# A change to a kernel

A Trainium2 kernel in Tile for eight cores. Each change is traced through the code before it is run; then its result is given, and at the end why.

## The inputs

From the reference program:

~~~python
D_MODEL = 2048
BATCH = 1
SEQ = 512
DEPTH = 2
GRID_W = 64
CTX_LEN = 256
EPS = 1e-6
CHUNK = 128
A_WIDTH = D_MODEL // 2
A_GROUPS = 8
A_GROUP_DIM = A_WIDTH // A_GROUPS
B_HEADS = 8
B_QK_DIM = 64
B_V_DIM = 2 * B_QK_DIM
B_QK_WIDTH = B_HEADS * 2 * B_QK_DIM
B_WIDTH = B_HEADS * B_V_DIM
Q_BLOCK = 128
ROPE_BASE = 10000.0
C_WIDTH = D_MODEL
C_CONV_W = 31
C_PAD = (C_CONV_W - 1) // 2
A_U_END = A_WIDTH
A_V_END = A_U_END + A_WIDTH
A_G_END = A_V_END + A_WIDTH
B_Q_END = A_G_END + B_QK_WIDTH
B_K_END = B_Q_END + B_QK_WIDTH
B_V_END = B_K_END + B_WIDTH
EVEN_IN = B_V_END + B_WIDTH
EVEN_MIX = A_WIDTH + B_WIDTH
ODD_IN = 3 * C_WIDTH
N_EVEN = (DEPTH + 1) // 2
N_ODD = DEPTH // 2
kernel_name = "hybrid_gmlp_diffattn_conformer_prefix_dit"
_first_inputs = setup_float32
~~~

The reference program's inputs, by name, type and shape, before any split over the cores:

~~~text
x: bfloat16 [1, 512, 2048]
c: bfloat16 [1, 2048]
ctx: bfloat16 [1, 256, 2048]
c_ctx: bfloat16 [2048]
e_norm_g: bfloat16 [1, 2048]
e_ada_w: bfloat16 [1, 2048, 6144]
e_ada_b: bfloat16 [1, 6144]
e_w_in: bfloat16 [1, 2048, 7168]
e_a_vnorm_g: bfloat16 [1, 1024]
e_a_ws: bfloat16 [1, 8, 128, 128]
e_a_bs: bfloat16 [1, 8, 128]
e_b_qnorm_g: bfloat16 [1, 64]
e_b_knorm_g: bfloat16 [1, 64]
e_b_lambda: bfloat16 [1, 4, 64]
e_b_onorm_g: bfloat16 [1, 128]
e_w_out: bfloat16 [1, 2048, 2048]
o_norm_g: bfloat16 [1, 2048]
o_ada_w: bfloat16 [1, 2048, 6144]
o_ada_b: bfloat16 [1, 6144]
o_w_in: bfloat16 [1, 2048, 6144]
o_dw_w: bfloat16 [1, 31, 2048]
o_dw_b: bfloat16 [1, 2048]
o_ln_g: bfloat16 [1, 2048]
o_ln_b: bfloat16 [1, 2048]
o_w_out: bfloat16 [1, 2048, 2048]
~~~

## The kernel

This version passes the check below. Parts that the changes do not touch are left out, as marked.

~~~python
import numpy as np
from concourse import bass, mybir
from concourse.bass_primitives import MemoryType
from concourse.libnrt import PhysicalAddress
from concourse.replica_groups import get_dma_mask_from_physical, logical_to_physical_core_id
AF = mybir.ActivationFunctionType
OP = mybir.AluOpType
AX = mybir.AxisListType
BF, F32, F16, I32 = mybir.dt.bfloat16, mybir.dt.float32, mybir.dt.float16, mybir.dt.int32
ALL = ("core_a", "core_b", "hbm")
ENG = {mybir.EngineType.PE, mybir.EngineType.Activation, mybir.EngineType.DVE, mybir.EngineType.Pool, mybir.EngineType.SP}
P = 128
# ... lines 13 to 37 left out
def kernel(tc, ins, outs):
    nc = tc.nc
    out = outs[0]
    V, S, T, G = nc.vector, nc.scalar, nc.tensor, nc.gpsimd
    sync = nc.sync
    with (
        tc.tile_pool(name="cst", bufs=1) as cst,
        tc.tile_pool(name="big", bufs=1) as big,
        tc.tile_pool(name="ex", bufs=1) as ex,
        tc.tile_pool(name="wk", bufs=2) as wk,
        tc.tile_pool(name="dr", bufs=1, space=MemoryType.DRAM) as dr,
        tc.psum_pool(name="ps", bufs=2) as ps,
    ):
        def psB(name):
            return ps.tile([P, 2, 512], F32, name=name, tag="B", bufs=2)
        def psS(name, dt=F32):
            n = 512 if dt == F32 else 1024
            return ps.tile([P, n], dt, name=name, tag="s", bufs=4)
# ... lines 56 to 115 left out
        wo0 = big.tile([P, 16, 256], BF, name="wo0")
# ... lines 117 to 136 left out
        def after(tile, c):
            sync.dma_start(out=gt_[:, c:c + 1], in_=tile[:, 0:1])
        a0m = [ex.tile([P, 4], F32, name=f"a0m{s}") for s in range(2)]
        a0g = [ex.tile([P, 8, 4], F32, name=f"a0g{s}") for s in range(2)]
        st0m = ex.tile([P, 4], F32, name="st0m")
        st0g = ex.tile([P, 8, 4], F32, name="st0g")
        yam = ex.tile([P, 512], BF, name="yam")
        yag = ex.tile([P, 8, 512], BF, name="yag")
        HS = (slice(0, 256), slice(256, 512))
        YS = (slice(0, 256), slice(256, 384), slice(384, 512))
        YQ = ((0, 1), (2,), (3,))
        ybm = [ex.tile([P, q.stop - q.start], BF, name=f"ybm{q.start}") for q in YS]
        ybt = ex.tile([P, 4096], BF, name="ybt")
        ybg = [ybt[:, 8 * q.start:8 * q.stop].rearrange("p (r f) -> p r f", r=8) for q in YS]
        st1m = ex.tile([P, 4], F32, name="st1m")
        st1g = ex.tile([P, 8, 4], F32, name="st1g")
        XN = (258, 256)
        x1m = [[ex.tile([P, XN[h]], BF, name=f"x1m{h}{j}") for j in range(2)] for h in range(2)]
        x1t_ = ex.tile([P, 16 * (XN[0] + XN[1])], BF, name="x1t_")
        x1o = (0, 16 * XN[0])
        x1g = [[x1t_[:, x1o[h] + 8 * XN[h] * j:x1o[h] + 8 * XN[h] * (j + 1)].rearrange("p (r f) -> p r f", r=8) for j in range(2)]
               for h in range(2)]
        st2m = ex.tile([P, 8], F32, name="st2m")
        st2g = ex.tile([P, 8, 8], F32, name="st2g")
        y2m_ = ex.tile([P, 1024], BF, name="y2m_")
        y2m = [y2m_[:, 256 * i:256 * i + 256] for i in range(4)]
        y2v = [yag[:].rearrange("p r f -> p (r f)").rearrange("p (i r f) -> p i r f", i=2, r=8),
               ybt[:].rearrange("p (i r f) -> p i r f", i=2, r=8)]
# ... lines 165 to 171 stand in the diff
                s = free_sems.pop()
                n = cc.remote_dma_broadcast_einops(dst, src[:], remote_sem=s, repeat="R p f -> S p R f")
                cc.wait_inc(s, n, acquire=[dst])
            def to_rank0(bufs):
                slots = [free_sems.pop() for _ in bufs]
                for arm in tc.SwitchCoreId([mybir.EngineType.Pool], n=512):
                    rank = arm.logical % 8
                    phys = [logical_to_physical_core_id(arm.logical - rank + r, arm.node_id_4) for r in range(8)]
                    masks = [get_dma_mask_from_physical(p, phys[0]) for p in phys]
                    if rank:
                        pa = PhysicalAddress.from_phys(phys[0], node_id=arm.node_id_4)
                        for b, s in zip(bufs, slots):
                            cc.remote_dma(b[:, rank], b[:, 0], remote_sem=s, pid=pa.pnc, routing_id=pa.rid, dma_engine_mask=masks[rank])
                    else:
                        n = sum(m.bit_count() for m in masks[1:])
                        for b, s in zip(bufs, slots):
                            cc.wait_inc(s, n, acquire=[b[:, 1:8]])
            def rsqrt(dst, src, shape, E=V):
                k = "v" if E is V else "g"
                h = wk.tile(shape, F32, name="rs_h", tag="rs_h" + k)
                ti = wk.tile(shape, I32, name="rs_i", tag="rs_i" + k)
                t = wk.tile(shape, F32, name="rs_t", tag="rs_t" + k)
                V.tensor_scalar(ti[:], src.bitcast(I32), 1, None, op0=OP.logical_shift_right)
                E.tensor_scalar(h[:], src, -0.5, None, op0=OP.mult)
                E.tensor_scalar(ti[:], ti[:], -1.0, 1597463007.0, op0=OP.mult, op1=OP.add)
                y = ti[:].bitcast(F32)
                for _ in range(2):
                    E.tensor_tensor(t[:], y, y, op=OP.mult)
                    E.tensor_tensor(t[:], t[:], h[:], op=OP.mult)
                    if E is V:
                        E.scalar_tensor_tensor(dst, t[:], 1.5, y, op0=OP.add, op1=OP.mult)
                    else:
                        E.tensor_scalar(t[:], t[:], 1.5, None, op0=OP.add)
                        E.tensor_tensor(dst, t[:], y, op=OP.mult)
                    y = dst
            idb = cst.tile([P, P], BF, name="idb")
            idh = cst.tile([P, P], F16, name="idh")
            V.tensor_copy(idb[:], idf[:])
# ... lines 210 to 212 left out
            G.memset(onesb[:], 1.0)
            G.memset(onesf[:], 1.0)
            ssx = cst.tile([P, 6], F32, name="ssx")
            rx = cst.tile([P, 6], F32, name="rx")
            xT = big.tile([P, 16, 768], BF, name="xT", tag="hi")
            def x_T(i):
                for h in range(2):
                    pt = psS("pt", BF)
                    for k in range(8):
                        t = 8 * h + k
                        T.transpose(pt[:, k * P:(k + 1) * P], xr[i][:, t * P:(t + 1) * P], idb[:])
                    (S.copy if h == 0 else V.tensor_copy)(xT[:, 8 * h:8 * h + 8, i * P:(i + 1) * P],
                                                          pt[:].rearrange("p (t c) -> p t c", c=P))
            def x_stats(i):
                S.activation(wo0[:, 0:8, :].rearrange("p a b -> p (a b)"), xr[i], AF.Square, accum_out=ssx[:, i:i + 1])
            sac = cst.tile([32, P], F32, name="sac")
            S.activation(sac[:], sa[:], AF.Silu)
            pc = psS("pc")
# ... lines 231 to 233 left out
            pcv = pc[:, 0:32].rearrange("p (c t) -> p t c", c=2)
            V.tensor_copy(ch[:, :, 0:2], pcv)
            V.tensor_tensor(ch[:, :, 2:4], pcv, ch[:, :, 0:2], op=OP.subtract)
            def ada_mv(w, s, dst, first=True):
                for t in range(16):
                    for j in range(2):
                        T.matmul(dst[:, j * 4:j * 4 + 4], lhsT=w[:, s, t, j * P:(j + 1) * P], rhs=ch[:, t, :],
                                 start=(first and t == 0 and j == 0), stop=(t == 15), skip_group_check=True)
            pa = psS("pa")
            ada_mv(ada, 1, pa[:, 0:8])
            psm = psS("psm", BF)
            T.transpose(psm[:, 0:32], se[:], idb[0:32, 0:32])
            sm = cst.tile([P, P], F32, name="sm")
            V.tensor_copy(sm[:, 0:8], psm[:, 0:8])
            after(sm, 0)
            loads_main()
            mb = cst.tile([P, 4, 2], F32, name="mb")
            mg = cst.tile([P, 2, 2], F32, name="mg")
            V.tensor_scalar(mb[:, 0:2], sm[:, 4:6].unsqueeze(2).broadcast_to([P, 2, 2]), 1.0, None, op0=OP.add)
            V.tensor_copy(mg[:], sm[:, 0:2].unsqueeze(2).broadcast_to([P, 2, 2]))
            def ada_out(s, pa):
                pav = pa[:, 0:8].rearrange("p (j c) -> p j c", c=4)
                mv = a0m[s][:].rearrange("p (j c) -> p j c", c=2)
                mbs = mb[:, 2 * s:2 * s + 2]
                V.tensor_tensor(mbs, pav[:, :, 2:4], mbs, op=OP.add)
                V.tensor_tensor(mv, pav[:, :, 0:2], mbs, op=OP.add)
                if s == 0:
                    V.tensor_tensor(mv, mv, mg[:], op=OP.mult)
# ... lines 262 to 285 stand in the diff
                pb2 = psS("pb2")
                T.matmul(pb2[:, 0:P], lhsT=onesb[:], rhs=rb[:, 512:640], start=True, stop=True)
                S.copy(bc[:], pb[:])
                S.copy(bsb[:], pb2[:, 0:P])
                lamt = cst.tile([P, 2, 64], F32, name="lamt")
                lv = bc[:, 128:384].rearrange("p (a b d) -> p a b d", a=2, b=2)
                G.tensor_tensor(lamt[:], lv[:, :, 0, :], lv[:, :, 1, :], op=OP.mult)
                G.tensor_scalar(bc[:, 0:64], bc[:, 0:64], 0.125, None, op0=OP.mult)
                for g in range(2):
                    gb = bc[:, g * 64:g * 64 + 64]
                    G.tensor_tensor(cg[:, :, g, :], rope[:, :, 0, :], gb.unsqueeze(1).broadcast_to([P, 4, 64]), op=OP.mult)
                    gv_ = gb.rearrange("p (h r f) -> p h r f", h=2, r=2)
                    so = sg[:, :, g, :].rearrange("p i (h r f) -> p i h r f", h=2, r=2)
                    rs = rope[:, :, 1, :].rearrange("p i (h r f) -> p i h r f", h=2, r=2)
                    for r in range(2):
                        for h in range(2):
                            G.tensor_tensor(so[:, :, h, r, :], rs[:, :, h, r, :],
                                            gv_[:, h, 1 - r, :].unsqueeze(1).broadcast_to([P, 4, 16]), op=OP.mult)
                return lamt
            bc = cst.tile([P, 512], F32, name="bc")
            bsb = cst.tile([P, P], F32, name="bsb")
            cg = cst.tile([P, 4, 2, 64], F32, name="cg")
            sg = cst.tile([P, 4, 2, 64], F32, name="sg")
            nlam = cst.tile([P, 1], F32, name="nlam")
            lam2 = cst.tile([P, 2], F32, name="lam2")
            def lam_exp(lamt):
                V.tensor_reduce(lam2[:], lamt[:], axis=AX.X, op=OP.add)
                S.activation(lam2[:], lam2[:], AF.Exp)
                S.activation(sgd[0:32, :], sac[:, 0:1], AF.Silu)
            def lam_consts():
                V.tensor_tensor(nlam[:], lam2[:, 1:2], lam2[:, 0:1], op=OP.subtract)
                V.tensor_scalar(nlam[:], nlam[:], -LAMBDA_INIT, None, op0=OP.add)
            wring = x1t_[:, 0:4096].bitcast(F16)
            wcr = x1t_[:, 4096:8192].bitcast(F16)
            w0bh = w0b[:].bitcast(F16)
            inv = cst.tile([P, 6], F32, name="inv")
            qa = [psB("qa0"), psB("qa1")]
# ... lines 323 to 325 left out
            def a_of(t, c):
                r, j = t // 2, t % 2
                return a0g[0][:, r, j * 2 + c:j * 2 + c + 1]
            def wprime(t):
# ... lines 330 to 332 left out
                V.scalar_tensor_tensor(wl, w0a[:, t, 0:256], a_of(t, 0), wh[:, 0:256], op0=OP.mult, op1=OP.subtract)
                return wh, wl
            def wprime_c(t):
                o = (t % 4) * 384
                wh, wl = wcr[:, o:o + 256], wcr[:, o + 256:o + 384]
                S.activation(wh, w0a[:, t, 128:384], AF.Copy, scale=a_of(t, 1))
                V.scalar_tensor_tensor(wl, w0a[:, t, 128:256], a_of(t, 1), wh[:, 0:128], op0=OP.mult, op1=OP.subtract)
# ... lines 340 to 353 left out
            def sh_w(t, secs):
                for q in secs:
                    w = w0a[:, t, q * P:(q + 1) * P] if q < 4 else w0b[:, q - 4, t, :]
                    T.matmul(pw7[:, q * 4:q * 4 + 4], lhsT=w, rhs=sh4[:, t, :], start=(t == 0 and q == 0), stop=(t == 15),
                             skip_group_check=True)
            shc = cst.tile([P, 7, 2], F32, name="shc")
            shl = cst.tile([P, 7, 2], F32, name="shl")
            sh3p = cst.tile([P, 42 + 125], F16, name="sh3p")
            sh3 = sh3p[:, 0:42].rearrange("p (q c x) -> p q c x", c=2, x=3)
            shr = cst.tile([P, 9 * P], F16, name="shr")
            i3p = cst.tile([P, 18 + 125], F16, name="i3p")
            i3 = i3p[:, 0:18].rearrange("p (i x) -> p i x", x=3)
            ir = cst.tile([P, 6 * P], F16, name="ir")
            rwz = [cst.tile([P, 512], BF, name=f"rwz{z}") for z in range(2)]
            for z in (sh3p, shr, i3p, ir, *rwz):
                G.memset(z[:], 0.0)
            def split3(dst, col, pat):
                h, l = pat
                for x in h:
                    V.tensor_copy(dst(x), col)
                V.tensor_tensor(dst(l), col, dst(h[0]), op=OP.subtract)
            def sh_cols(q0, q1):
                pq = pw7[:, q0 * 4:q1 * 4].rearrange("p (s m c) -> p s m c", m=2, c=2)
                V.tensor_copy(shl[:, q0:q1], pq[:, :, 1, :])
                V.tensor_tensor(shc[:, q0:q1], pq[:, :, 0, :], shl[:, q0:q1], op=OP.add)
                split3(lambda x: sh3[:, q0:q1, :, x], shc[:, q0:q1], ((0, 2), 1))
            def sh_rows(secs, c0):
                pr = psS("psr", F16)
# ... lines 382 to 391 stand in the diff
                pr = psS("pir", F16)
                for i in range(6):
                    T.transpose(pr[:, i * P:(i + 1) * P], i3p[:, 3 * i:3 * i + P], idh[:])
                S.copy(ir[0:3, :], pr[0:3, 0:6 * P])
            def x_rexp():
                for lo, n, g, r0 in ((0, 4, 4, 0), (16, 2, 2, 4)):
                    v = rexp[:, lo:lo + n * g].rearrange("p (i g) -> p i g", g=g)
                    V.tensor_copy(v, rx[:, r0:r0 + n].unsqueeze(2).broadcast_to([P, n, g]))
                V.scalar_tensor_tensor(r2e[:], rexp[:], 1.0 / 64, rexp[:], op0=OP.mult, op1=OP.mult)
            def x_rstd_b():
                prx = bcast_rows_pe(dhr[0], "prx")
                S.copy(rxb[:], prx[:])
            rexp = cst.tile([P, 20], F32, name="rexp")
            r2e = cst.tile([P, 20], F32, name="r2e")
            rxb = wcr[:, 1536:2560].bitcast(F32)
            LAG = 4
            wp, wpc = {}, {}
            cx = psS("cx")
            pw7 = psS("pw7")
            wp[0] = wprime(0)
            x_T(0)
            sh4v = sh4[:].rearrange("p (r j) c -> p r j c", j=2)
            shg = a0g[1][:].rearrange("p r (j c) -> p r j c", c=2)
            for t in range(16 + LAG):
                if 4 <= t < 14:
                    wp[t + 2] = wprime(t + 2)
                u = t - LAG
                if 0 <= u < 14:
# ... lines 420 to 427 left out
                    wp[2] = wprime(2)
                    pass_x(0, (2,))
                    pass_x(1, (2,))
                    x_T(3)
                    wp[3] = wprime(3)
                    pass_x(2, (0, 1, 2))
                    for tt in range(3):
                        pass_x(tt, (3,))
                    wp[4] = wprime(4)
                    wpc[0] = wprime_c(0)
                    wp[5] = wprime(5)
                    wpc[1] = wprime_c(1)
                elif t < 3:
                    continue
                elif t < 16:
                    pass_x(t, (0, 1, 2, 3))
                if u >= 0:
                    pass_c(u)
                if t == 3:
                    x_T(4)
                    x_T(5)
                if t == 4:
                    pa2 = psS("pa2")
                    ada_mv(ada, 0, pa2[:, 0:8])
                    ada_out(1, pa2)
                if t == 6:
                    V.tensor_copy(sh4v[:, :, :, 0:2], shg)
                    V.tensor_tensor(sh4v[:, :, :, 2:4], shg, sh4v[:, :, :, 0:2], op=OP.subtract)
# ... lines 456 to 464 stand in the diff
                    x_rstd_pe()
                if t == 9:
                    lamt = bcast_consts()
                if t == 10:
                    lam_exp(lamt)
                if t == 14:
                    lam_consts()
                    pw = psS("pw", BF)
                    T.transpose(pw[:, 0:P], wsr[:], idb[:])
                    T.transpose(pw[:, P:2 * P], sb[:], idb[:])
                    wsT = cst.tile([P, P], BF, name="wsT")
                    S.copy(wsT[:], pw[:, 0:P])
                    S.copy(sm[:, 8:P], pw[:, P + 8:2 * P])
                if 6 <= t < 11:
                    for tt in range(3 * (t - 6), 3 * (t - 6) + (3 if t < 10 else 4)):
                        sh_w(tt, range(4))
                if t == 14:
                    pg = psS("pg")
                    ada_mv(ada, 2, pg[:, 0:8])
                    gt0 = cst.tile([P, 2], F32, name="gt0")
                    pgv = pg[:, 0:8].rearrange("p (j c) -> p j c", c=4)
# ... lines 486 to 492 stand in the diff
                if 11 <= t < 16:
                    for tt in range(3 * (t - 11), min(16, 3 * (t - 11) + (3 if t < 15 else 4))):
                        sh_w(tt, (5, 4, 6))
                        if tt % 2 == 0:
                            S.activation(w0bh[:, :, tt, :], w0b[:, :, tt, :], AF.Copy, scale=a_of(tt, 0))
                        else:
                            G.tensor_scalar(w0bh[:, :, tt, :], w0b[:, :, tt, :], a_of(tt, 0), None, op0=OP.mult)
                if t == 15:
                    for i in range(4):
                        T.matmul(acc(i), lhsT=ir[:, i * P:(i + 1) * P], rhs=shr[:, 0:512], start=False, stop=True)
            x_rexp()
            for i in range(2):
                T.matmul(cx[:, i * 256:(i + 1) * 256], lhsT=ir[:, (4 + i) * P:(5 + i) * P], rhs=shr[:, 512:768], start=False, stop=True,
                         skip_group_check=True)
            v16 = cst.tile([P, 6, P], F16, name="v16")
            gbg = wcr[:, 2560:3584].bitcast(F32).rearrange("p (i c) -> p i c", i=4)
            ssk = cst.tile([P, 20], F32, name="ssk")
            rk = cst.tile([P, 20], F32, name="rk")
            qn = {}
            def src_qk(i):
                if i < 4:
                    return acc(i)[:, 0:256].rearrange("p (g d) -> p g d", d=64), slice(i * 4, i * 4 + 4)
                j = i - 4
                return cx[:, j * 256:j * 256 + 128].rearrange("p (g d) -> p g d", d=64), slice(16 + 2 * j, 18 + 2 * j)
            def ev_sq(i):
                s, sl = src_qk(i)
                n = s.shape[1]
                sq = wk.tile([P, 4, 64], F32, name="sqk", tag="f1k", bufs=7)
                S.activation(sq[:, 0:n], s, AF.Square)
                V.tensor_reduce(ssk[:, sl], sq[:, 0:n], axis=AX.X, op=OP.add)
            def ev_rs(sl):
                V.tensor_tensor(ssk[:, sl], ssk[:, sl], r2e[:, sl], op=OP.mult)
                V.tensor_scalar(ssk[:, sl], ssk[:, sl], EPS, None, op0=OP.add)
                rsqrt(rk[:, sl], ssk[:, sl], [P, sl.stop - sl.start])
                V.tensor_tensor(rk[:, sl], rk[:, sl], rexp[:, sl], op=OP.mult)
            def ev_qn(i):
# ... lines 529 to 531 left out
                V.tensor_tensor(qn[i][:, 0:n], s, rk[:, sl].unsqueeze(2).broadcast_to([P, n, 64]), op=OP.mult)
            def ev_v(i):
                if i < 4:
                    S.activation(v16[:, i, :], acc(i)[:, 256:384], AF.Copy, scale=rx[:, i:i + 1])
                    S.activation(gbg[:, i, :], acc(i)[:, 384:512], AF.Silu, scale=rx[:, i:i + 1])
                else:
                    S.activation(v16[:, i, :], cx[:, (i - 4) * 256 + 128:(i - 4) * 256 + 256], AF.Copy, scale=rx[:, i:i + 1])
            tqs = {}
            def rope1(i):
                ev_qn(i)
                R = wk.tile([P, 4, 64], F32, name="R", tag="f1k", bufs=7)
                Bm = None
                if i < 4:
                    Bm = wk.tile([P, 4, 64], F32, name="Bm", tag="f1k", bufs=7)
                    for g in range(2):
# ... lines 547 to 549 left out
                        G.tensor_tensor(R[:, 2 * g:2 * g + 2], qn[i][:, 2 * g:2 * g + 2],
                                        cg[:, i, g].unsqueeze(1).broadcast_to([P, 2, 64]), op=OP.mult)
                        for r in range(2):
                            V.tensor_tensor(bv[:, :, :, r, :], qv[:, :, :, 1 - r, :],
                                            sv[:, :, r, :].unsqueeze(1).broadcast_to([P, 2, 2, 16]), op=OP.mult)
                else:
                    V.tensor_tensor(R[:, 2:4], qn[i][:, 0:2], bc[:, 64:128].unsqueeze(1).broadcast_to([P, 2, 64]), op=OP.mult)
                tqs[i] = (R, Bm)
            def rope2(i):
                R, Bm = tqs[i]
                tq = wk.tile([P, 640], F16, name="tq", tag="tq", bufs=2)
# ... lines 561 to 563 left out
                if i < 4:
                    V.tensor_tensor(R[:], R[:], Bm[:], op=OP.add)
                    V.tensor_copy(tv[:, :, 0:64], R[:])
                    V.tensor_tensor(tv[:, 0:2, 64:128], R[:, 0:2], tv[:, 0:2, 0:64], op=OP.subtract)
                else:
                    V.tensor_copy(tv[:, 0:2, 0:64], R[:, 2:4])
                G.tensor_copy(tv[:, kb:kb + 2, 64:128], tv[:, kb:kb + 2, 0:64])
                G.tensor_tensor(tq[:, 0:P].rearrange("p (g d) -> p g d", d=64), R[:, 2:4], tv[:, kb:kb + 2, 0:64], op=OP.subtract)
            def rope_pe(i, copy=S.copy):
                tq = tqs[i]
                pq = psS("pq", F16)
# ... lines 575 to 579 left out
                cs = slice(i * P, (i + 1) * P)
                if i < 4:
                    copy(QT[:, :, cs], pq[:, 0:256].rearrange("p (m c) -> p m c", m=2))
                copy(KT[:, :, cs], pq[:, 256:512].rearrange("p (m c) -> p m c", m=2))
                copy(KL[0:64, :, cs], pq[0:64, 512:768].rearrange("p (m c) -> p m c", m=2))
# ... lines 585 to 589 left out
            sync.dma_start(out=wo0[:], in_=ins["e_w_out"][0].rearrange("(t p) d -> p t d", p=P))
            w1 = big.tile([P, 3, 16, 256], BF, name="w1", tag="xr")
# ... lines 592 to 597 left out
            G.memset(att[64:P, 2560:4096], 0.0)
# ... lines 599 to 605 left out
            pv = psS("pv")
# ... lines 607 to 626 left out
            gsq = wk.tile([P, 4, P], F32, name="gsq", tag="f2k", bufs=4)
# ... lines 628 to 631 left out
            for i in range(4):
                S.activation(gv[:, i, :], pv[:, i * P:(i + 1) * P], AF.Gelu, scale=rx[:, i:i + 1])
            pu = psS("pu")
# ... lines 635 to 640 left out
            gather(st0g[:], st0m)
            after(st0m, 1)
            for s in (1, 0, 2):
                sync.dma_start(out=w1[:, s], in_=w1v[s][:, :, own])
            fill(pu, 4, 12, 16)
            pgl = psS("pgl")
# ... lines 647 to 655 left out
            um = wk.tile([P, 512], F32, name="um", tag="f2k", bufs=4)
# ... lines 657 to 663 left out
            sgg = wk.tile([P, 512], F32, name="sgg", tag="f2k", bufs=4)
# ... lines 665 to 667 left out
            G.tensor_scalar(smh[:], sm[:, 22:23], 0.5, None, op0=OP.mult)
            smo = cst.tile([P, 1], F32, name="smo")
            G.tensor_scalar(smo[:], sm[:, 23:24], 1.0 - LAMBDA_INIT, None, op0=OP.mult)
            G.tensor_scalar(bsb[:], bsb[:], 0.5, None, op0=OP.mult)
            xoT = y2m_[:].rearrange("p (j c) -> p j c", j=2)
            pxo = psS("pxo", BF)
            for j in range(2):
                for i in range(4):
                    T.transpose(pxo[:, j * 512 + i * P:j * 512 + (i + 1) * P], xo[:, i, j * P:(j + 1) * P], idb[:])
            th = wk.tile([P, 512], F32, name="th", tag="f2k", bufs=4)
            S.activation(th[:], sgg[:], AF.Tanh, scale=0.5)
            S.preload_act_table_set("natural_log_exp_and_others")
# ... lines 680 to 682 left out
            G.tensor_scalar(idn[:], idf[:], nlam[:], None, op0=OP.mult)
            sums = {}
            def scores_pe(qt, m):
                qs = slice(qt * P, (qt + 1) * P)
                sc = psB("sc")
# ... lines 688 to 691 left out
            def scores_ev(qt, m, scf):
                nm = wk.tile([P, 1], F32, name="nm", tag="nm", bufs=4)
                V.tensor_reduce(nm[:], scf, axis=AX.X, op=OP.max, negate=True)
                if m == 0:
                    sums[qt] = wk.tile([P, 2], F32, name="sums", tag="sums", bufs=4)
                S.activation(prs[(qt * 2 + m) % 6], scf, AF.Exp, bias=nm[:], accum_out=sums[qt][:, m:m + 1])
            def scores(qt, m):
                scores_ev(qt, m, scores_pe(qt, m))
            def diag_w(qt, E=None):
                dg = wk.tile([P, 2, P], F16, name="dg", tag="dg")
                rc = wk.tile([P, 2], F32, name="rc", tag="rc", bufs=4)
                V.reciprocal(rc[:], sums[qt][:])
                V.tensor_scalar(dg[:, 0, :], idh[:], rc[:, 0:1], None, op0=OP.mult)
                if E is S:
                    S.activation(dg[:, 1, :], idn[:], AF.Copy, scale=rc[:, 1:2])
# ... lines 707 to 713 left out
            G.memset(eps_t[:], EPS)
            PTs = {}
            def mix_pe(qt):
                pps[qt] = []
                for c in range(2):
                    pp = psS("pp")
# ... lines 720 to 723 left out
                    pps[qt].append(pp)
            def mix_ev(qt, c, E):
                if c == 0:
                    PTs[qt] = wk.tile([P, 768], F16, name="PT", tag="PT")
                E(PTs[qt][:, c * 384:(c + 1) * 384], pps[qt][c][:, 0:384])
            def pv_pe(qt):
                pos[qt] = pos[0][:, P:2 * P] if qt == 1 else psS("po")[:, 0:(2 * P if qt == 0 else P)]
                for kt in range(6):
                    T.matmul(pos[qt][:, 0:P], lhsT=PTs[qt][:, kt * P:(kt + 1) * P], rhs=v16[:, kt, :], start=(kt == 0), stop=(kt == 5))
            def pv_sq(qt):
                oj = wk.tile([P, P], F32, name="oj", tag="oj")
                S.activation(oj[:], pos[qt][:, 0:P], AF.Square, accum_out=sso[:, qt:qt + 1])
            ybs = {}
            def finish_a(q0, q1):
                sl = slice(q0, q1)
                S.activation(rso[:, sl], sso[:, sl], AF.Ln, scale=1.0 / 128, bias=eps_t[:])
                S.activation(rso[:, sl], rso[:, sl], AF.Exp, scale=-0.5)
            def finish_y(h):
                for qt in YQ[h]:
                    ybs[qt] = wk.tile([P, P], F16, name="yb", tag="yb", bufs=4)
                    V.scalar_tensor_tensor(ybs[qt][:], pos[qt][:, 0:P], rso[:, qt:qt + 1], gbg[:, qt, :], op0=OP.mult, op1=OP.mult)
            def finish_b(h):
                py = psS("py", F16)
# ... lines 747 to 751 left out
            def gmlp_norm():
                rv = cst.tile([P, 4], F32, name="rv")
                sv0 = cst.tile([P, 4], F32, name="sv0")
                V.tensor_reduce(sv0[:], st0g[:].rearrange("p r i -> p i r"), axis=AX.X, op=OP.add)
                V.tensor_scalar(sv0[:], sv0[:], 1.0 / 1024, EPS, op0=OP.mult, op1=OP.add)
                S.activation(rv[:], sv0[:], AF.Ln)
                S.activation(rv[:], rv[:], AF.Exp, scale=-0.5)
                G.tensor_tensor(vn[:], gv[:], rv[:].unsqueeze(2).broadcast_to([P, 4, P]), op=OP.mult)
            def gmlp_mix_pe():
                pmx = psS("pmx")
# ... lines 762 to 764 left out
            def gmlp_mix(pmx):
                m2 = wk.tile([P, 4, P], F32, name="m2", tag="f2k", bufs=4)
                V.scalar_tensor_tensor(m2[:], pmx[:].rearrange("p (n q) -> p n q", n=4), smh[:],
                                       bsb[:].unsqueeze(1).broadcast_to([P, 4, P]), op0=OP.mult, op1=OP.add)
                return m2
            def gmlp_send(m2, th):
                G.tensor_tensor(yam[:], m2[:].rearrange("p n q -> p (n q)"), th[:], op=OP.mult)
                gather(yag[:], yam)
# ... lines 773 to 778 left out
            def odd_fin(k):
# ... lines 780 to 782 left out
                elif k == 1:
                    V.tensor_tensor(m1[:], pov[:, :, 0], m1l[:], op=OP.add)
                    for j in range(2):
                        G.tensor_copy(x1m[0][j][:, 256:258], m1[:, j:j + 1].broadcast_to([P, 2]))
                    sync.dma_start(out=gtd[:].rearrange("j p -> p j"), in_=m1[:, 4:6])
                else:
                    V.scalar_tensor_tensor(a1[:], m1[:, 2:4], 1.0, sm[:, 8:10], op0=OP.add, op1=OP.mult)
                    for j in range(2):
                        G.tensor_scalar(xa[:, j, :], xoT[:, j, :], a1[:, j:j + 1], None, op0=OP.mult)
                    G.tensor_tensor(ga[:], a1[:], gt0[:, 0:2], op=OP.mult)
# ... lines 793 to 796 left out
            def taps_init():
                G.tensor_tensor(id64[:], idb[:, 0:64], idb[:, 64:128], op=OP.add)
                for g in range(2):
                    G.tensor_copy(smx[64 * g:64 * g + 64, :], sm[64 - 64 * g:128 - 64 * g, 32:94])
            def taps(j, E, qs=(0, 1)):
                n = 31 - ND[j]
                shape = [P, n, 64]
                for q in qs:
                    w = (sm[:, 32:94], smx[:, 0:62])[q]
                    w = w.rearrange("p (k j) -> p k j", j=2)[:, ND[j]:31, j]
                    E.tensor_tensor(dgw[:, j, ND[j]:31, q * 64:q * 64 + 64], w.unsqueeze(2).broadcast_to(shape),
                                    id64[:].unsqueeze(1).broadcast_to(shape), op=OP.mult)
            dgw = big.tile([P, 2, 31, P], BF, name="dgw", tag="hi")
            xa = dgw[:].rearrange("p j k c -> p (j k c)")[:, 5888:7936].bitcast(F32).rearrange("p (j c) -> p j c", j=2)
            def warm(n):
                w = psS("warm")
                for _ in range(n):
                    T.matmul(w[:], lhsT=idb[:], rhs=wo0[:, 0:2, :], start=True, stop=True)
            G.tensor_tensor(ugm[:], sgg[:], ugm[:], op=OP.mult)
            gmlp_norm()
            G.tensor_tensor(th[:], th[:], ugm[:], op=OP.mult)
            G.tensor_tensor(th[:], th[:], ugm[:], op=OP.add)
            s00 = scores_pe(0, 0)
            s01 = scores_pe(0, 1)
            po_ = psS("po_")
# ... lines 822 to 851 left out
            taps(0, G, (0,))
# ... lines 853 to 866 left out
            px1 = [psB("px1a"), psB("px1b")]
            def w0(j, hs, src, k0, first, r0=0, r1=8):
                for r in range(r0, r1):
                    T.matmul(px1[j][:, 0, hs], lhsT=wo0[:, k0 + r, j * P:(j + 1) * P], rhs=src[:, r, :],
                             start=(first and r == 0), stop=(not first and r == 7), skip_group_check=True)
            def w0a(j, r0, r1):
                w0(j, slice(0, 512), yag, 0, True, r0, r1)
# ... lines 874 to 914 left out
            def proj(dst, s, j, h0=0, h1=2, t0=0, t1=16):
                for h in range(h0, h1):
                    for t in range(t0, t1):
                        r, jj = t % 8, t // 8
                        n = 257 if h == 0 else 256
                        T.matmul(dst[h][:, 0:n], lhsT=w1[:, s, 2 * r + jj, j * P:(j + 1) * P],
                                 rhs=x1g[h][jj][:, r, 0:n], start=(t == 0), stop=(t == 15), skip_group_check=True)
            def halves(name):
                p = psB(name)
                return [p[:, 0], p[:, 1], p[:, :, 0:256], p[:, 0, 256:257]]
            pst = psS("pst")
# ... lines 926 to 933 left out
            gather(st1g[:], st1m)
# ... lines 935 to 937 left out
            for j in range(2):
                G.memset(yp[j][:, 0:15], 0.0)
                G.memset(yp[j][:, 527:542], 0.0)
            def two(a):
                return a.rearrange("p (h c) -> p h c", h=2)
            def glu_b(j, pb):
                tb = wk.tile([P, 512], F32, name="tb", tag="f2k", bufs=4)
                V.tensor_tensor(two(tb[:]), pb[2], two(rbc[:]), op=OP.mult)
# ... lines 946 to 948 left out
            def glu_a(j, pa):
                ta = wk.tile([P, 512], F32, name="ta", tag="f2k", bufs=4)
                V.tensor_tensor(two(ta[:]), pa[2], two(rbc[:]), op=OP.mult)
# ... lines 952 to 954 left out
            def rows_t(vecs, n, name, z, E):
                pt = psS(name + "t", BF)
                for q in range(n):
                    T.transpose(pt[:, q * P:(q + 1) * P], vecs[:, 2 * q:2 * q + P], idb[:])
                E(rwz[z][0:2, 0:n * P], pt[0:2, 0:n * P])
                return rwz[z]
            def rows_b(rw, n, name):
                p = psS(name)
                T.matmul(p[:, 0:n * P], lhsT=onesb[:], rhs=rw[:, 0:n * P], start=True, stop=True)
                return p
            def pairs(name):
                p = cst.tile([P, 8 + 126], BF, name=name)
                G.memset(p[:], 0.0)
                return p, p[:, 0:8].rearrange("p (q x) -> p q x", x=2)
            def hilo(dst, src, E=V):
                E.tensor_copy(dst[:, :, 0], src)
                E.tensor_tensor(dst[:, :, 1], src, dst[:, :, 0], op=OP.subtract)
# ... lines 972 to 975 left out
            def cross(j, E0, E1):
                for i, E in enumerate((E0, E1)):
                    E(yx[j][64 * i:64 * i + 64, :], yp[j][64 - 64 * i:128 - 64 * i, 256 * i:256 * i + 286])
# ... lines 979 to 989 left out
                        r = slice(64 * i, 64 * i + 64)
                        for g in range(2):
                            y = yp[j][r, 256 * i + k:256 * i + k + 256] if g == i else yx[j][r, k:k + 256]
                            q = 0 if g == i else 64
                            T.matmul(pc[64 * g:64 * g + 64, i, 0:256], lhsT=dgw[r, j, k, q:q + 64], rhs=y,
                                     start=(k == ND[j]), stop=(k == 30), tile_position=(64 * i, 64 * g))
            def conv_ev(j, pc):
                for h in range(2):
                    hs = slice(h * 256, (h + 1) * 256)
                    V.tensor_tensor(cvb[:, j, hs], pc[:, h, 0:256], accs[j][:, hs], op=OP.add)
                    S.activation(sqc[:, j, hs], cvb[:, j, hs], AF.Square)
            def ln_stats():
                pst2 = psS("pst2")
                for q, src in enumerate((cvb, sqc)):
                    for i in range(4):
                        for j in range(2):
                            T.matmul(pst2[:, q * 4 + i:q * 4 + i + 1], lhsT=src[:, j, i * P:(i + 1) * P], rhs=onesk[:, 0:1],
                                     start=(j == 0), stop=(j == 1))
                V.tensor_copy(st2m[:], pst2[:, 0:8])
                gather(st2g[:], st2m)
            sgt = late[:, 7168:8192].rearrange("p (j c) -> p j c", j=2)
            def gate(c):
                if c == 0:
                    for j in range(2):
                        tg = wk.tile([P, 256], F32, name="tg", tag="f2k", bufs=4)
                        V.tensor_tensor(tg[:], pgh[0][:, j, 0:256], rbc[:, 0:256], op=OP.mult)
                        V.tensor_copy(shw[:, j:j + 1], pgh[0][:, j, 256:257])
                        S.activation(sgt[:, j, 0:256], tg[:], AF.Silu, bias=shw[:, j:j + 1])
# ... lines 1018 to 1024 stand in the diff
            def diag_b(k, v, p):
                for x in range(2):
                    V.tensor_scalar(d2[:, k, x], idb[:], v[:, 0, x:x + 1], None, op0=OP.mult)
                for x in range(2):
                    T.matmul(p[:, k * P:(k + 1) * P], lhsT=onesb[:], rhs=d2[:, k, x], start=(x == 0), stop=(x == 1))
            def ln_c(i, pm):
                c = slice(i * P, (i + 1) * P)
                z = wk.tile([P, 2, P], F32, name="z", tag="f2k", bufs=4)
                V.tensor_tensor(z[:], cvb[:, :, c], (pm[:, c] if i else pm).unsqueeze(1).broadcast_to([P, 2, P]), op=OP.subtract)
                return z
            def ln_z(i, pr, z):
                c = slice(i * P, (i + 1) * P)
                V.tensor_tensor(z[:], z[:], (pr[:, c] if i else pr).unsqueeze(1).broadcast_to([P, 2, P]), op=OP.mult)
                for j in range(2):
                    S.activation(z[:, j], z[:, j], AF.Silu, scale=sm[:, 16 + j:17 + j], bias=sm[:, 18 + j:19 + j])
                return z
            def ln_y(i, z):
                V.tensor_tensor(y2m[i].rearrange("p (j c) -> p j c", j=2), z[:], sgt[:, :, i * P:(i + 1) * P], op=OP.mult)
                gather(y2g[i], y2m[i])
            def final(i):
                pf = psS("pf")
                for t in range(16):
                    c0 = (t % 2) * P
                    T.matmul(pf[:, 0:256], lhsT=y2g[i][:, t // 2, c0:c0 + P], rhs=wo1[:, t, :], start=(t == 0), stop=False, skip_group_check=True)
                for j in range(2):
                    T.matmul(pf[:, j * P:(j + 1) * P], lhsT=x1b[:, j, i * P:(i + 1) * P], rhs=idb[:], start=False, stop=(j == 1),
                             skip_group_check=True)
                V.tensor_copy(og[i][:, 0], pf[:, 0:256])
# ... lines 1053 to 1056 left out
            V.tensor_reduce(s1[:], st1g[:].rearrange("p r i -> p i r"), axis=AX.X, op=OP.add)
            V.tensor_scalar(s1[:], s1[:], 1.0 / 2048, EPS, op0=OP.mult, op1=OP.add)
            r1 = cst.tile([P, 4], F32, name="r1")
            S.activation(r1[:], s1[:], AF.Ln)
            S.activation(r1[:], r1[:], AF.Exp, scale=-0.5)
            v1p, v1 = pairs("v1")
            hilo(v1, r1[:])
            rbc = late[:, 4096:5120].bitcast(F32)
            onesk = cst.tile([P, 1], BF, name="onesk")
            V.memset(onesk[:], 1.0 / 2048)
            taps(0, G, (1,))
            taps(1, G)
            S.activation(sgd[:], s1[:, 0:1], AF.Sigmoid)
            rw1 = rows_t(v1p, 4, "prb", 0, V.tensor_copy)
            proj(pb[0], 1, 0, 1, 2, 8, 16)
            prb = rows_b(rw1, 4, "prb")
            S.copy(rbc[:], prb[:])
            proj(pa[0], 0, 0, 1, 2)
            tb0 = glu_b(0, pb[0])
            glu(0, pa[0], glu_a(0, pa[0]), tb0)
            pb[1] = halves("pb1")
            pa[1] = halves("pa1")
            proj(pb[1], 1, 1)
            cross(0, G.tensor_copy, G.tensor_copy)
            conv_dve(0, 0, 3)
            for q in range(4):
                G.tensor_tensor(wo1[:, 4 * q:4 * q + 4], wo1[:, 4 * q:4 * q + 4], gtb[:].unsqueeze(1).broadcast_to([P, 4, 256]), op=OP.mult)
            tb1 = glu_b(1, pb[1])
            proj(pa[1], 0, 1)
            conv_dve(0, 3, ND[0])
            glu(1, pa[1], glu_a(1, pa[1]), tb1)
            cross(1, V.tensor_copy, S.copy)
            pc = [psB("pc0"), psB("pc1")]
            conv(0, pc[0])
            conv_dve(1, 0, 2)
            conv_ev(0, pc[0])
# ... lines 1093 to 1099 stand in the diff
                    if c == 0:
# ... lines 1101 to 1107 stand in the diff
            ln_stats()
            S.preload_act_table_set("natural_log_exp_and_others")
            s2 = cst.tile([P, 8], F32, name="s2")
            var = cst.tile([P, 4], F32, name="var")
            r2 = cst.tile([P, 4], F32, name="r2")
            vmp, vm = pairs("vm")
            vrp, vr = v1p, v1
            V.tensor_reduce(s2[:], st2g[:].rearrange("p r i -> p i r"), axis=AX.X, op=OP.add)
            V.tensor_tensor(var[:], s2[:, 0:4], s2[:, 0:4], op=OP.mult)
            V.tensor_copy(vm[:, :, 0], s2[:, 0:4])
            V.tensor_tensor(var[:], s2[:, 4:8], var[:], op=OP.subtract)
            V.tensor_tensor(vm[:, :, 1], s2[:, 0:4], vm[:, :, 0], op=OP.subtract)
            V.tensor_scalar(var[:], var[:], 0.0, EPS, op0=OP.max, op1=OP.add)
            S.activation(r2[:], var[:], AF.Ln)
            S.activation(r2[:], r2[:], AF.Exp, scale=-0.5)
            S.activation(sgd[:], s1[:, 0:1], AF.Silu)
            p0 = psS("p0")
            gates(14)
            diag_b(0, vm, p0)
            rwm = rows_t(vmp, 4, "pm", 0, V.tensor_copy)
            hilo(vr, r2[:])
            gates(8)
            diag_b(1, vr, p0)
            gates(2)
            c0 = ln_c(0, p0[:, 0:P])
            z = [ln_z(0, p0[:, P:2 * P], c0)]
# ... lines 1134 to 1142 stand in the diff
            ln_y(1, z[1])
            gate(2)
            z.append(ln_z(3, pr, ln_c(3, pm)))
            ln_y(2, z[2])
            gate(3)
            ln_y(3, z[3])
            for i in range(4):
                final(i)
            rows = [(0, 0, P), (1, 0, P), (2, 0, P), (3, 0, 64), (3, 64, P)]
            to_rank0([og[i][a:b] for i, a, b in rows])
            for i, a, b in rows:
                sync.dma_start(out=out[0, i * P + a:i * P + b, :], in_=og[i][a:b].rearrange("p r f -> p (r f)"))
~~~

## The check

Each version is built for the chip and then run in the instruction-level simulator with its race detector on. The run must end, and the outputs must be finite and agree with the reference within bounds. A version can fail by a data race, a semaphore race, a deadlock, NaN or inf, wrong values, a read of memory that it has not written, or a refusal by the build. The simulator fills memory that was never written with NaN and refuses most reads of bytes that still belong to an earlier tile. Tile gives a tile its slot at its first write; tiles of one tag take their slots in the order in which the code first writes them, while other ready work may be reordered; a deadlock over slots is found when the kernel is built.

## Change 1, to the kernel above

~~~diff
--- before.py
+++ after.py
@@ -165,7 +165,8 @@
         y2g = [y2v[i // 2][:, i % 2] for i in range(4)]
         ogv = x1t_[:, 0:8192].rearrange("p (i r f) -> p i r f", i=4, r=8)
         og = [ogv[:, i] for i in range(4)]
-        dests = [*a0g, st0g, yag, ybt, st1g, x1t_, st2g]
+        og[2] = wo0[:].rearrange("p t d -> p (t d)")[:, 0:2048].rearrange("p (r f) -> p r f", r=8)
+        dests = [wo0, *a0g, st0g, yag, ybt, st1g, x1t_, st2g]
         with tc.manual_schedule(engines=ENG), tc.collective(replica_groups=[list(range(8))], shared_outs=[d[:] for d in dests], sems=25) as cc:
             free_sems = list(cc.sems)
             def gather(dst, src):
@@ -262,24 +263,22 @@
                 gather(a0g[s][:], a0m[s])
             ada_out(0, pa)
             V.tensor_copy(mb[:, 2:4], sm[:, 2:4].unsqueeze(2).broadcast_to([P, 2, 2]))
-            def bcast_rows_d(vec, name):
+            def bcast_rows_d(vec, name, E):
                 d = wk.tile([P, 2, 512], BF, name=name + "_d", tag="f2k", bufs=4)
                 vl = wk.tile([P, 4], F32, name=name + "_l", tag="vl")
                 vh = wk.tile([P, 4], BF, name=name + "_h", tag="vh")
-                V.tensor_copy(vh[:], vec[:, 0:4])
+                E.tensor_copy(vh[:], vec[:, 0:4])
                 for i in range(4):
-                    V.tensor_scalar(d[:, 0, i * P:(i + 1) * P], idb[:], vec[:, i:i + 1], None, op0=OP.mult)
-                V.tensor_tensor(vl[:], vec[:, 0:4], vh[:], op=OP.subtract)
+                    E.tensor_scalar(d[:, 0, i * P:(i + 1) * P], idb[:], vec[:, i:i + 1], None, op0=OP.mult)
+                E.tensor_tensor(vl[:], vec[:, 0:4], vh[:], op=OP.subtract)
                 for i in range(4):
-                    V.tensor_scalar(d[:, 1, i * P:(i + 1) * P], idb[:], vl[:, i:i + 1], None, op0=OP.mult)
+                    E.tensor_scalar(d[:, 1, i * P:(i + 1) * P], idb[:], vl[:, i:i + 1], None, op0=OP.mult)
                 return d
             def bcast_rows_pe(d, name):
                 p = psS(name)
                 for q in range(2):
                     T.matmul(p[:], lhsT=onesb[:], rhs=d[:, q, :], start=(q == 0), stop=(q == 1))
                 return p
-            def bcast_rows(vec, name):
-                return bcast_rows_pe(bcast_rows_d(vec, name), name)
             def bcast_consts():
                 pb = psS("pb")
                 T.matmul(pb[:], lhsT=onesb[:], rhs=rb[:, 0:512], start=True, stop=True)
@@ -382,10 +381,12 @@
                 for n, (q, c) in enumerate(secs):
                     T.transpose(pr[:, n * P:(n + 1) * P], sh3p[:, 6 * q + 3 * c:6 * q + 3 * c + P], idh[:])
                 S.copy(shr[0:3, c0:c0 + len(secs) * P], pr[0:3, 0:len(secs) * P])
-            def x_rstd():
-                t = wk.tile([P, 6], F32, name="xs_t", tag="xs_t")
+            def x_rstd(t):
                 V.tensor_scalar(t[:], ssx[:], 1.0 / 2048, EPS, op0=OP.mult, op1=OP.add)
-                rsqrt(rx[:], t[:], [P, 6])
+                S.preload_act_table_set("natural_log_exp_and_others")
+                S.activation(rx[:], t[:], AF.Ln)
+                S.activation(rx[:], rx[:], AF.Exp, scale=-0.5)
+            def x_inv(t):
                 V.tensor_tensor(inv[:], t[:], rx[:], op=OP.mult)
                 split3(lambda x: i3[:, :, x], inv[:], ((0, 1), 2))
             def x_rstd_pe():
@@ -456,9 +457,11 @@
                 if 4 <= t < 10:
                     x_stats(t - 4)
                 if t == 10:
-                    x_rstd()
+                    xs_t = wk.tile([P, 6], F32, name="xs_t", tag="xs_t")
+                    x_rstd(xs_t)
                 if t == 11:
-                    dhr = [bcast_rows_d(rx, "prx")]
+                    x_inv(xs_t)
+                    dhr = [bcast_rows_d(rx, "prx", G)]
                 if t == 13:
                     x_rstd_b()
                 if t == 12:
@@ -486,7 +489,7 @@
                     gtl = cst.tile([P, 2], F32, name="gtl")
                     V.tensor_tensor(gtl[:], pgv[:, :, 2], sm[:, 6:8], op=OP.add)
                     V.tensor_tensor(gt0[:], pgv[:, :, 0], gtl[:], op=OP.add)
-                if t == 11:
+                if t == 12:
                     sh_cols(0, 4)
                 if t == 14:
                     sh_rows(((0, 0), (1, 0), (2, 0), (3, 0), (1, 1), (2, 1)), 0)
@@ -1018,7 +1021,7 @@
                     return
                 cs = slice(c * P, (c + 1) * P)
                 tg = wk.tile([P, 2, P], F32, name="tg", tag="f2k", bufs=4)
-                V.tensor_tensor(tg[:], pgh[1][:, :, c * P - 256:c * P - 128], rbc[:, cs].unsqueeze(1).broadcast_to([P, 2, P]), op=OP.mult)
+                V.tensor_tensor(tg[:], pgt[c - 2], rbc[:, cs].unsqueeze(1).broadcast_to([P, 2, P]), op=OP.mult)
                 for j in range(2):
                     S.activation(sgt[:, j, cs], tg[:, j], AF.Silu, bias=shw[:, j:j + 1])
             d2 = late[:, 8704:9216].rearrange("p (k x c) -> p k x c", k=2, x=2)
@@ -1093,7 +1096,10 @@
             conv(1, pc[1])
             conv_dve(1, 2, ND[1])
             conv_ev(1, pc[1])
-            pgh = [psB("pgh0"), psB("pgh1")]
+            pgh = [psB("pgh0")]
+            pgt = []
+            def gate_ps():
+                pgt.append(psS("pgt")[:, 0:256].rearrange("p (j c) -> p j c", j=2))
             todo = [(c, j, t) for c in (0, 2, 3) for j in range(2) for t in range(16)]
             def gates(n):
                 for c, j, t in todo[:n]:
@@ -1101,7 +1107,7 @@
                         proj([pgh[0][:, j, :]], 2, j, 0, 1, t, t + 1)
                     else:
                         cs = slice(c * P - 256, c * P - 128)
-                        T.matmul(pgh[1][:, j, cs], lhsT=w1[:, 2, 2 * (t % 8) + t // 8, j * P:(j + 1) * P],
+                        T.matmul(pgt[c - 2][:, j, :], lhsT=w1[:, 2, 2 * (t % 8) + t // 8, j * P:(j + 1) * P],
                                  rhs=x1g[1][t // 8][:, t % 8, cs], start=(t == 0), stop=(t == 15), skip_group_check=True)
                 del todo[:n]
             gates(8)
@@ -1134,9 +1140,12 @@
             rwr = rows_t(vrp, 4, "pr", 1, V.tensor_copy)
             gate(0)
             pm = rows_b(rwm, 4, "pm")
+            gate_ps()
             gates(14)
             pr = rows_b(rwr, 4, "pr")
-            gates(64)
+            gates(18)
+            gate_ps()
+            gates(32)
             z.append(ln_z(1, pr, ln_c(1, pm)))
             ln_y(0, z[0])
             z.append(ln_z(2, pr, ln_c(2, pm)))
~~~

### Trace

**Step 1. The hunks in order.**
- `og[2]` moves from `x1t_` (elements 4096..6144) to `wo0`, first 2048 elements; `wo0` joins `dests`, and so `shared_outs`.
- `bcast_rows_d` takes an engine `E`; `bcast_rows` is deleted. Tags `f2k`, `vl`, `vh`.
- `x_rstd(t)` uses a table preload, Ln and Exp instead of `rsqrt`; `x_inv(t)` splits off.
- At t == 10 `xs_t` is made and `x_rstd` runs; at t == 11 `x_inv` and `bcast_rows_d(rx, "prx", G)` run.
- `sh_cols(0, 4)` moves from t == 11 to t == 12 (PSUM `pw7`).
- `gate(c)` reads `pgt[c - 2]`; `pgh1` (tag B) goes and two `pgt` tiles (tag s) come.
- `gates(64)` becomes `gates(18)`, `gate_ps()`, `gates(32)`.

**Step 2. Shape and dtype of `og[2]`.** `wo0` is [P, 16, 256] BF, 4096 elements per partition. The slice 0:2048 rearranged with r=8 gives [P, 8, 256], as in `ogv`. `b[:, rank]` for ranks 1 to 7 gives elements 256·rank onward, ending at 2048. No index leaves the tile.

**Step 3. Can a remote write to rank 0's `wo0` meet a live read there?** Printed accesses to `wo0`, apart from those through `og[2]`, are the Square scratch in `x_stats`, the load `sync.dma_start(out=wo0[:]...)`, the matmuls in `w0`, and those in `warm`. A peer sends `og[2]` after its `final(2)`, whose matmuls read `y2g[2][:, t // 2, ...]`, rank 0's share included. Rank 0 sends that share in `ln_y(2, z[2])`. The operand `sgt` of that product comes from `gate(2)`, which waits for rank 0's c=2 gate matmuls. These follow every printed `w0` matmul on TensorE, and the Trainium skill's TensorE page states that matmuls start and complete in program order. The `w0` matmuls in turn waited for the load, and the load for the Square writes. The new bytes are free by then. Left-out lines might carve another buffer out of `wo0`; none printed does.

**Step 4. Why `x1t_` needs the same question.** `x1g[1]` spans 4128 to 8224. The c=3 gate matmuls read it, and `gate(2)` no longer waits for them, because it reads only `pgt[0]`. The old `og[2]` at 4096..6144 would have met those reads; it has left. `og[3]` at 6144..8192 is sent by peers only after rank 0's `ln_y(3)`, after `gate(3)`, which reads `pgt[1]`, written by c=3. `og[0]` and `og[1]` lie at 0..4096, inside `x1g[0]` (0..4128), read last by c=0, which `gate(0)` covers before any `ln_y`. Each region has its chain.

**Step 5. Unwritten bytes on the other ranks.** Every rank runs `sync.dma_start(out=out[...], in_=og[i][a:b]...)` over all eight slots. On ranks 1 to 7, slots 1..7 of `og[2]` hold loaded weights, since the load covers all of `wo0`. Written bytes, finite.

**Step 6. Gate counts.** `todo` has 3·2·16 = 96 entries. Before `gate_ps()`: 8 + 14 + 8 + 2 = 32, exactly c=0, so no entry indexes `pgt` while it is empty. Then `gates(14)` does c=2, j=0, t=0..13; `gates(18)` does j=0 t=14,15 and j=1 t=0..15. Total 64. The second `gate_ps()` makes `pgt[1]`, and `gates(32)` does c=3. For c=3, `cs` is 128:256 on the rhs while the output is `pgt[1][:, j, :]`, 128 wide: shapes agree.

**Step 7. Two groups in one bank.** `pgt[0]` holds j=0 and j=1 in one 2 KiB bank. The j=1 start clears the written bits of the whole bank; would j=0 lose its sum? j=0's sixteenth matmul precedes j=1's first, and the skill's PSUM page says that bits are cleared, not data. The j=0 data stay for the read. The `pr` matmul between the pieces lies in another tile, hence another bank.

**Step 8. Slots of tag s (4).** The order is pst2, p0, pmt, prt, pm, pgt0, pr, pgt1, pf×4. pst2 ends at `st2m`'s copy. p0 ends at `ln_z(0)`, written before `gate(0)` and needing no later tile. pmt and prt end at their copies to `rwz`. Then pm, pgt0, pr and pgt1 are live: four, all fitting. pf0 needs pgt0 released, in `gate(2)`; that needs only pgt0. pf1 follows pm's release by `ln_c(3, pm)`, which stands behind `gate(2)`, pf2 follows pr's in `ln_z(3)`, pf3 follows pgt1's in `gate(3)`. All waits point to earlier code, so no cycle. Tag B loses a tile: pc0, pc1, pgh0.

**Step 9. `x_rstd` on ScalarE.** `x_stats(5)` runs at t = 9, so `ssx` is complete at t = 10. `V.tensor_scalar(t[:], ssx...)` adds EPS, so Ln has a positive input; Exp with scale −0.5 gives t^(−1/2). `rx` is [P, 6] F32, wholly written. Is the accuracy enough? The skill gives exp up to 165 ULP in [1,2), about 2e-5 relative. `inv = t·rx` and `rx` together leave an error of that order, far below bf16 operands. The active table changes back for later Silu by loads the build inserts.

**Step 10. `x_inv` and its readers.** `xs_t` is bound at t = 10 and read at t = 11; its tag has no other printed tile. `inv` and `i3` are written at t = 11; `x_rstd_pe` reads `i3p` at t = 12, and `ir` is read at t = 15. Writers come first.

**Step 11. GpSimd in `bcast_rows_d`.** Operands `idb`, `vec`, `vh`, `vl`, `d` are all SBUF. A [P, 1] F32 scalar on bf16 input is the same form as `G.tensor_scalar(w0bh..., a_of(tt, 0)...)`. Work is partition by partition, so of `vh`, `vl` and `d`, which GpSimd writes here, each Q7 core reads only what it wrote. `dhr` is ready for `x_rstd_b` at t = 13. The printed code calls `bcast_rows` nowhere, and `bcast_rows_d` only here; left-out lines cannot be checked for it.

**Step 12. `sh_cols(0, 4)` at t = 12.** It reads `pw7` columns 0..15. Sections 0..3 end at t = 10 (tt 12..15). At t = 11 `sh_w(tt, (5, 4, 6))` with tt 0..2 writes columns 16..27 with start false, leaving columns 0..15. Tile orders the VectorE read against TensorE writes in the bank, on both sides. The first user, `sh_rows`, is at t = 14, so one turn of delay costs no data.

**Step 13. Weighing.** No printed line leads to a fault. The riskiest new access is the peers' write of `og[2]` into rank 0's `wo0`; `ln_y(2, z[2])` closes it, since its send follows the c=2 gate matmuls and so all `w0` matmuls. What remains is a hidden caller of `bcast_rows` or a hidden alias of `wo0`. The forecast is that the version will pass.

Verdict before the run: it passes the check (chance of passing: 86 in 100).

### Result

The version passed the check.

## Why change 1 passed

A near version failed with a data race:

~~~text
concourse.bass_interp.WorkerRaceCondition: Worker process crashed during simulation: 1 (exit code 1)
Worker 1 raised bass_rust.RaceCondition: Multi-core race on x1t__159: prior op issued by core 0, current op issued by core 4 (detected on core 0)
WRITE(x1t__159) without proper synchronization with prior op READ(x1t__159) which is core 0 PE instruction #2787, but this WRITE is only synchronized with core 0 PE instructions through #2747.
[cut]
~~~

From that version to this one:

~~~diff
--- before.py
+++ after.py
@@ -166,5 +166,6 @@
         ogv = x1t_[:, 0:8192].rearrange("p (i r f) -> p i r f", i=4, r=8)
         og = [ogv[:, i] for i in range(4)]
-        dests = [*a0g, st0g, yag, ybt, st1g, x1t_, st2g]
+        og[2] = wo0[:].rearrange("p t d -> p (t d)")[:, 0:2048].rearrange("p (r f) -> p r f", r=8)
+        dests = [wo0, *a0g, st0g, yag, ybt, st1g, x1t_, st2g]
         with tc.manual_schedule(engines=ENG), tc.collective(replica_groups=[list(range(8))], shared_outs=[d[:] for d in dests], sems=25) as cc:
             free_sems = list(cc.sems)
~~~

The likeliest break was rank 0's landing buffer for `og[2]`. Splitting the gate PSUM into `pgt[0]` and `pgt[1]` lets `gate(2)`, which reads `pgt[c - 2]`, go ahead without the c=3 matmuls. `ln_y(2, z[2])` can then send rank 0's share, and peers can run `final(2)` and write `og[2]` into rank 0 while its c=3 matmuls still read `x1g[1]`.

In the near version `og[2]` was `ogv[:, 2]`, elements 4096 to 6144 of `x1t_`; `x1g[1]` occupies 4128 to 8224. Its message names a core 4 WRITE on `x1t_` against a core 0 PE READ #2787, ordered only through #2747. The pair is `og[2]` and a c=3 gate matmul: the move of `og[2]`, with `wo0` added to `dests` for it, is the only difference, and the c=3 matmuls are the only printed TensorE reads of those elements that `gate(2)` does not wait for.

`og[2] = wo0[:]...` with `dests = [wo0, ...]` removes that overlap. The printed `w0` readers of `wo0` precede the c=2 matmuls on TensorE, whose matmuls the skill says complete in program order. `og[3]` stays safe: `ln_y(3, z[3])` needs `gate(3)`, which reads the c=3 result.

Before the change, c=2 and c=3 shared the banks of `pgh[1]` (one for each `j`) and `gates(64)` stood before `gate(2)`, so `gate(2)` waited for both. The rule, from code and message: a remote write needs a chain from the destination's last local reader.

On a chip. No chip run of this version is shown, and a pass in the simulator leaves that open.

The trace in hindsight. Steps 3 and 4 decided it: step 4 named the very overlap that the near version's message reports, and step 3 closed the new home in `wo0`. Step 3 lists `warm` among the readers of `wo0` but its chain covers only the printed `w0` matmuls; no call of `warm` is printed, so that part rested on unseen lines. Step 11 likewise could not see every caller of `bcast_rows` and `bcast_rows_d`. Step 9 budgets the Exp error only and gives no figure for Ln. The pass settles these three doubts for the simulator: no alias or late reader raced, the build found no missing name, and the values stayed within bounds. The counts (32 before the first `gate_ps()`, then 14, 18 and 32) recount correctly.

To carry over. When a shared PSUM tile is split so that a consumer waits for fewer matmuls, list every remote write whose ordering hung on the longer wait, and check that its landing bytes no longer overlap what the remaining matmuls read, or that another chain orders the write after those reads.
